# A change to a kernel

A Trainium2 kernel in raw Bass. Each change is traced through the code before it is run; then its result is given, and at the end why.

## The inputs

From the reference program:

~~~python
D_MODEL = 1024
BATCH = 1
SEQ = 512
DEPTH = 1
CHUNK = 64
N_HEADS = 8
HEAD_DIM = 64
D_ATTN = N_HEADS * HEAD_DIM
LEFT_CHUNKS = 8
BAND = (LEFT_CHUNKS + 1) * CHUNK
REL_CLIP = 128
N_REL = 2 * REL_CLIP + 1
D_CONV = D_MODEL // 2
CONV_W = 31
N_BRANCH = 2
D_IN = 2 * D_CONV + 3 * D_ATTN + N_BRANCH * D_MODEL
PEER_HEADS = 8
PEER_NKEYS = 128
PEER_N = PEER_NKEYS * PEER_NKEYS
PEER_DQ = 256
PEER_DH = PEER_DQ // 2
PEER_TOPK = 16
PEER_BLOCK = 128
EPS = 1e-6
NEG_INF = -1e30
kernel_name = 'hybrid_conv_chunkattn_peer_adaln'
_drawn_inputs = setup_inputs
def setup_inputs(seed: int = 0) -> dict:
    key = jax.random.key(seed)
    ks = jax.random.split(key, 24)
    f32 = jnp.float32
    def nrm(k, shape, scale):
        return jax.random.normal(k, shape, f32) * scale
    L, D = DEPTH, D_MODEL
    return {
        'x': nrm(ks[0], (BATCH, SEQ, D), 1.0),
        'c': nrm(ks[1], (BATCH, D), 1.0),
        'w_ada': nrm(ks[2], (L, D, 6 * D), 0.5 * D ** -0.5),
        'b_ada': nrm(ks[3], (L, 6 * D), 0.02),
        'norm1_g': 1.0 + nrm(ks[4], (L, D), 0.1),
        'norm2_g': 1.0 + nrm(ks[5], (L, D), 0.1),
        'w_in': nrm(ks[6], (L, D, D_IN), D ** -0.5),
        'conv_dw': nrm(ks[7], (L, CONV_W, D_CONV), CONV_W ** -0.5),
        'conv_b': nrm(ks[8], (L, D_CONV), 0.02),
        'conv_ln_g': 1.0 + nrm(ks[9], (L, D_CONV), 0.1),
        'conv_ln_b': nrm(ks[10], (L, D_CONV), 0.02),
        'w_conv_out': nrm(ks[11], (L, D_CONV, D), D_CONV ** -0.5),
        'q_norm_g': 1.0 + nrm(ks[12], (L, HEAD_DIM), 0.1),
        'k_norm_g': 1.0 + nrm(ks[13], (L, HEAD_DIM), 0.1),
        'rel_bias': nrm(ks[14], (L, N_HEADS, N_REL), 0.5),
        'w_attn_out': nrm(ks[15], (L, D_ATTN, D), D_ATTN ** -0.5),
        'w_out': nrm(ks[16], (L, D, D), D ** -0.5),
        'peer_wq': nrm(ks[17], (L, D, PEER_HEADS * PEER_DQ), D ** -0.5),
        'peer_keys': nrm(ks[18], (L, PEER_HEADS, 2, PEER_NKEYS, PEER_DH), PEER_DH ** -0.5),
        'peer_u': nrm(ks[19], (L, PEER_N, D), D ** -0.5),
        'peer_v': nrm(ks[20], (L, PEER_N, D), PEER_HEADS ** -0.5),
    }
def setup_inputs(seed=0):
    import zlib
    import numpy as np
    out = dict(_drawn_inputs(seed))
    spreads = {}
    factors = {'b_ada': 4.096,
     'norm1_g': 4.14,
     'norm2_g': 2.697,
     'conv_b': 8.0,
     'conv_ln_g': 4.216,
     'conv_ln_b': 23.077,
     'q_norm_g': 8.0,
     'k_norm_g': 8.0,
     'rel_bias': 4.995}
    for name, (base, spread) in spreads.items():
        noise = np.random.default_rng([zlib.crc32(name.encode()), seed]).standard_normal(out[name].shape)
        drawn = base * np.exp(spread * noise) if base else spread * noise
        out[name] = __import__('jax').numpy.asarray(drawn.astype(out[name].dtype))
    for name, factor in factors.items():
        out[name] = (out[name] * factor).astype(out[name].dtype)
    return out
~~~

## The kernel

This version passes the check below. Parts that the changes do not touch are left out, as marked.

~~~python
from contextlib import ExitStack
import numpy as np
import concourse.bass as bass
from concourse import mybir
ACT = mybir.ActivationFunctionType
ALU = mybir.AluOpType
AX = mybir.AxisListType
F32 = mybir.dt.float32
F32R = mybir.dt.float32r
U32 = mybir.dt.uint32
BF16 = mybir.dt.bfloat16
F16 = mybir.dt.float16
P = 128
T = 512
D = 1024
DC = D // P
TT = T // P
# ... lines 18 to 23 left out
PH = 8
TOPK = 16
NKEY = 128
LOWEST = -3.0e38
MASKED = -1e30
RING = 4
# ... lines 30 to 35 left out
PAR_COLS = _at
GLU0, QK0, V0, MIX0 = 0, 8, 16, 20
GATES_FIRST = 6
MIX = []
# ... lines 40 to 50 left out
TB = 32
# ... lines 52 to 55 left out
assert LAG == 6 and PAIR == 8
ND = T - P
# ... lines 58 to 76 stand in the diff
HB = 8
PARTS = 2
# ... lines 79 to 84 left out
LAP = 4
LAPS = STEPS // LAP
PICKS_LAP = PICKS // LAPS
ROWS = 8
# ... lines 89 to 95 stand in the diff
ADA = 6 * DC
ADA_FIRST = 2 * DC
# ... lines 98 to 104 left out
def block_program(nc, w_front, w_sh, w_ada, c_d, par_d, const_d, selt_d, x_d, toep_d, keys_d, u_d, v_d, u_rows_d, g_d, a_d, x2_d, cond_d, out_d):
    ctx = ExitStack()
    with ctx:
        def sb(name, shape, dt=F32):
            return ctx.enter_context(nc.sbuf_tensor("sb_" + name, shape, dt))
        def sem(name):
            return ctx.enter_context(nc.semaphore(name))
        w_hi = sb("w_hi", [P, RING, 1024], F32R)
# ... lines 113 to 120 stand in the diff
        par = sb("par", [P, PAR_COLS])
        const = sb("const", [P, 5 * P])
# ... lines 123 to 126 left out
        small = sb("small", [P, 160])
        scr = sb("scr", [P, 13952])
        ident = const[:, 0:P]
# ... lines 130 to 135 left out
        def at(off, shape):
            n = int(np.prod(shape))
            v = scr[:, off:off + n]
            if len(shape) == 2:
                return v.rearrange("p (a b) -> p a b", b=shape[1])
            if len(shape) == 3:
                return v.rearrange("p (a b c) -> p a b c", b=shape[1], c=shape[2])
            return v
# ... lines 144 to 181 left out
        ijw = [at(o, [3, P]) for o in (12544, 11008)]
        rank = wat(3456, P).bitcast(BF16).rearrange("p (c k) -> p c k", c=2)
        ranku = wat(3712, 2 * P).bitcast(U32).rearrange("p (c k) -> p c k", c=2)
# ... lines 185 to 193 left out
        rstart, rstart2 = wat(3584, P), wat(3968, P)
# ... lines 195 to 202 left out
        ga = at(11776, [2, ND])
        tiles = [[at((3 * s + k) * 4 * ND, [4 * ND]) for k in range(3)] for s in range(2)]
# ... lines 205 to 211 left out
        idx3 = at(13184, [2, P]).bitcast(U32)
        w3 = at(13440, [P])
        dot8 = at(13568, [2, PICKS_LAP])
# ... lines 215 to 220 stand in the diff
            return rows_b[:, slot, :] if slot < 4 else rows_a[:, slot - 4, :]
        def early_fills(slot):
# ... lines 223 to 232 left out
        bank = [ctx.enter_context(nc.psum_tensor(f"bank{b}", [P, 512], F32)) for b in range(8)]
# ... lines 234 to 237 left out
        UB = bank[4:8]
# ... lines 239 to 258 left out
        old_in = [sem(f"old_in{i}") for i in range(2)]
# ... lines 260 to 262 left out
        gw_out = [sem(f"gw_out{i}") for i in range(2)]
        out_in = [sem(f"out_in{i}") for i in range(2)]
        w_round = sem("w_round")
        w_split = sem("w_split")
        w_used = sem("w_used")
# ... lines 268 to 314 left out
        tk_ok = sem("tk_ok")
        ro_ok = sem("ro_ok")
        te_ok = sem("te_ok")
        ijw_ok = sem("ijw_ok")
        ijt_ok = sem("ijt_ok")
        ijt_cp = sem("ijt_cp")
        hot_ok = sem("hot_ok")
        g_ok = sem("g_ok")
        g_cp = sem("g_cp")
        ge_ok = sem("ge_ok")
# ... lines 325 to 329 left out
        x2_out = sem("x2_out")
# ... lines 331 to 337 left out
        o_sum = sem("o_sum")
        o_cp = [sem(f"o_cp{i}") for i in range(DT)]
# ... lines 340 to 345 stand in the diff
            if n < V0:
                return sq_ok, DC + n - QK0 + 1
            if n < MIX0:
                return v_ok, n - V0 + 1
            if n < WOUT0:
                kind = MIX[n - MIX0]
# ... lines 352 to 355 left out
        def _(sp):
            for i in range(2):
                half = slice(i * DC // 2, (i + 1) * DC // 2)
# ... lines 359 to 388 left out
            with sp.Fori(1, FRONT // RING) as turn:
                for slot in range(RING):
                    load(turn * RING + slot, slot, w_front[bass.ds(turn * RING + slot, 1)]).then_inc(w_in[slot], 16)
            with sp.Fori(0, G_FIRST // RING) as turn:
                for slot in range(RING):
# ... lines 394 to 405 stand in the diff
                if not first:
# ... lines 407 to 416 stand in the diff
                for i in range(2):
                    sp.wait_ge(a_out[i], lap * (16 * LAP // 2) + 16 * LAP // 2)
                sp.dma_start(a_old[s], a_d[bass.ds(lap * LAP, LAP)].rearrange("a p t -> p a t")).then_inc(at_in[s], 16)
            def lap_loads(lap, s, first=False, last=False):
                def unit_load(c, src):
                    slot = (STEP0 + c) % RING
                    load(lap * (3 * LAP) + (STEP0 + c), slot, src).then_inc(w_in[slot], 16)
                for k in range(LAP):
# ... lines 425 to 427 left out
                        old_a(lap + 1, 1 - s, first)
                    if not (last and k == LAP - 1):
# ... lines 430 to 436 stand in the diff
                    if k == (3 if first else 2) and not last:
                        new_g(lap + 1, 1 - s, first)
                    if k == 1 and last:
                        sp.wait_ge(c_mul, 2 * LAP * (LAPS - 1))
                        sp.wait_ge(x2_out, 16)
                        sp.dma_start(xend, x2_d.rearrange("c p t -> p c t")).then_inc(x2_in, 16)
# ... lines 443 to 454 left out
        def _(pool):
# ... lines 456 to 459 left out
            for h in range(HEADS):
# ... lines 461 to 466 left out
                nc.gpsimd.memset(toeps[h % 4][0:CHUNK, T - CHUNK:T], MASKED).then_inc(msk_ok, 1)
            pool.wait_ge(o_ok, HEADS * TT)
            pool.wait_ge(cond_out, 16)
            pool.dma_start(cond2, cond_d.to_broadcast([P, D])).then_inc(cond2_in, 16)
            for n in range(ADA_FIRST, ADA):
                if n >= ADA_FIRST + 2:
                    pool.wait_ge(ada_used, n - 1 - SH_ROW)
# ... lines 474 to 495 stand in the diff
                pool.indirect_dma_start(row(slot), None, v_rows_d if which else u_rows_d,
                                        bass.IndirectOffsetOnAxis(ap=idx3[:, which, k:k + 1], axis=0)
# ... lines 498 to 503 left out
            for step_ in range(STEPS):
                for which in range(2):
                    for k in range(2):
                        pick = 2 * step_ + k + (0 if which else EARLY_DOTS)
                        if pick < PICKS:
# ... lines 509 to 515 stand in the diff
                            n += 1
        def round_unit(act, n, slot):
            act.wait_ge(w_in[slot], 16 * (n // RING + 1) if isinstance(n, int) else n[1])
            nn = n if isinstance(n, int) else n[0]
            if not isinstance(n, int) or n >= RING:
                act.wait_ge(w_used, nn - RING + 1)
            nc.scalar.activation(w_hi[:, slot, :], stage[:, slot, :], ACT.Copy).then_inc(w_round, 1)
        @block.scalar
        def _(act):
# ... lines 525 to 630 left out
            def mix_evac(n):
                kind = MIX[n - MIX0]
# ... lines 633 to 676 left out
            for m in range(DC):
                norm_chunk(m, DC, small[:, 16 + m:17 + m], mod[:, 3 * DC + m:3 * DC + m + 1])
                if m in (5, DC - 1):
                    half = int(m == DC - 1)
                    act.wait_ge(ht_ok, 4 * half + 4)
                    nc.scalar.activation(htok[:, half * 512:half * 512 + 512], XB[half][:, :], ACT.Copy).then_inc(ht_cp, 1)
            def wq_evac(c):
                n = WQ0 + c
                act.wait_ge(w_used, n + 1)
                if c >= 2:
                    act.wait_ge(ks_ok, c - 1)
# ... lines 688 to 693 stand in the diff
                if c >= 1:
# ... lines 695 to 701 left out
            nc.scalar.activation(rank_of.rearrange("p (r c) -> p r c", c=P),
                                 iota16.rearrange("p (r o) -> p r o", o=1).to_broadcast([P, TOPK, P]),
                                 ACT.Copy).then_inc(ro_ok, 1)
            def slab(t, per, b, first=False):
                q = t * per + b
                if not first:
                    k = (b - 1) % 4
# ... lines 709 to 715 stand in the diff
                    act.wait_ge(ge_ok, q)
                    src, dst = ga[:, k % 2, :], a_d[bass.ds(q - 1, 1)].rearrange("a p t -> p (a t)")
                    act.dma_start(dst, src).then_inc(a_out[k % 2], 16)
            def list_copies(tt, pos):
                act.wait_ge(ijt_ok, tt + 1)
                for c in range(3):
                    src = UB[pos][:, c * P:(c + 1) * P]
                    if c < 2:
                        nc.scalar.activation(ijb[:, tt * TURN_BATCHES:(tt + 1) * TURN_BATCHES, c, :],
# ... lines 725 to 734 stand in the diff
                    list_copies(0, (LIST_SLAB + 2) % 4)
# ... lines 736 to 742 stand in the diff
                        s = part % 2
                        if o == 0 and not (first and part < 2):
                            act.wait_ge(gw_out[s], it * (16 * TURN_TOKENS // TB // 2) + 16 * (part // 2))
                        act.wait_ge(g_ok, it * (TURN_TOKENS // 4) + (j + 1))
                        nc.scalar.activation(gb[:, s, :, o:o + 4], bank[j % 4][:, :].rearrange("p (t j) -> p j t", t=4),
                                             ACT.Copy, scale=1.0 / GATE_UNIT).then_inc(g_cp, 1)
# ... lines 749 to 752 left out
            def c_high(idx, pos, unit):
                act.wait_ge(c_mul, idx + 1)
                act.wait_ge(w_used, unit - 3 * LAP + 1)
# ... lines 756 to 762 stand in the diff
                                     ).then_inc(g8_ok, 1)
            c_high(0, 0, STEP0)
            act.wait_ge(row_used, EARLY_DOTS)
            nc.scalar.activation(g3[:, 0:EARLY_DOTS], dot_early, ACT.Gelu).then_inc(g8_ok, AHEAD_LAPS)
            act.wait_ge(a_out[0], 16 * EARLY // 2)
# ... lines 768 to 803 left out
        def _(dve):
            count = {"step": 0}
            def link(ins):
                count["step"] += 1
                ins.then_inc(step, 1)
                dve.wait_ge(step, count["step"])
            def mark(ins):
                count["step"] += 1
                ins.then_inc(step, 1)
                return count["step"]
            def split_unit(n, slot):
                dve.wait_ge(w_round, n + 1)
                nc.vector.tensor_tensor(w_lo[:, slot, :], stage[:, slot, :], w_hi[:, slot, :].bitcast(F32),
                                        ALU.subtract).then_inc(w_split, 1)
# ... lines 818 to 898 left out
            def conv(first, n):
                for k in range(first, min(first + n, CC * TAPS)):
# ... lines 901 to 907 left out
                    else:
                        dve.wait_ge(tap_ok, k - 1)
                        ins = nc.vector.scalar_tensor_tensor(out=y[:, i, :], in0=src, scalar=wt, in1=y[:, i, :],
# ... lines 911 to 1061 left out
            for m in range(DC + 2):
                if m < DC:
                    normal(m)
# ... lines 1065 to 1071 stand in the diff
                for part in range(5):
                    for p in range(2):
# ... lines 1074 to 1089 left out
            def topk_pair(units):
                last = {}
                for u_, (tt, h) in enumerate(units):
                    chains = first_level(tt, h)
                    dve.wait_ge(step, max(chains.values()))
                    for a0, na, nb, off in CAND:
                        a = sv[:, tt, 2 * h, a0:a0 + na].rearrange("p (k o) -> p k o", o=1).to_broadcast([P, na, nb])
                        b = sv[:, tt, 2 * h + 1, 0:nb].rearrange("p (o k) -> p o k", o=1).to_broadcast([P, na, nb])
                        last[u_] = mark(nc.vector.tensor_tensor(cand[:, u_, off:off + na * nb].rearrange(
                            "p (a b) -> p a b", b=nb), a, b, ALU.add))
                for part in range(5):
                    for u_, (tt, h) in enumerate(units):
                        v, ix = top[:, tt, h, :], pos[:, tt, h, :]
                        dve.wait_ge(step, last[u_])
                        if part == 0:
                            ins = nc.vector.max(v[:, 0:8], cand[:, u_, :])
                        elif part == 1:
                            ins = nc.vector.max_index(ix[:, 0:8], v[:, 0:8], cand[:, u_, :])
                        elif part == 2:
                            ins = nc.vector.match_replace(cand2[:, u_, :], v[:, 0:8], cand[:, u_, :], LOWEST)
                        elif part == 3:
                            ins = nc.vector.max(v[:, 8:16], cand2[:, u_, :])
                        else:
                            ins = nc.vector.max_index(ix[:, 8:16], v[:, 8:16], cand2[:, u_, :])
                        last[u_] = mark(ins)
                dve.wait_ge(step, count["step"])
            def below_top(tt):
                link(nc.vector.tensor_copy(small[:, 80 + PH * tt:80 + PH * tt + PH], top[:, tt, :, 0]))
                nc.vector.tensor_tensor(top[:, tt, :, :], top[:, tt, :, :],
                                        small[:, 80 + PH * tt:80 + PH * tt + PH].rearrange(
                                            "p (h o) -> p h o", o=1).to_broadcast([P, PH, TOPK]), ALU.subtract
                                        ).then_inc(tk_ok, 1)
            def indices(tt, piece):
                part, rest = ((0, 0), (0, 1), (0, 2), (0, 3), (1, 2), (1, 3), (2, 2))[piece]
# ... lines 1124 to 1132 left out
                if part == 0 and rest == 1:
# ... lines 1134 to 1137 left out
                    by_pick = rank.rearrange("p c (k h) -> p c h k", h=PH)
                    link(nc.vector.tensor_copy(by_pick[:, 0, :, :], r8.rearrange("p (h k) -> p h k", h=PH)))
                    link(nc.vector.scalar_tensor_tensor(out=rstart, in0=r8, scalar=16.0, in1=rstart, op0=ALU.mult, op1=ALU.min))
# ... lines 1141 to 1148 stand in the diff
                                                 rank_of.rearrange("p (r c) -> p r c", c=P), ALU.is_equal))
                    six = sif.rearrange("p (two r o h) -> p two r o h", two=2, r=TOPK, o=1)[:, part, :, :, :]
# ... lines 1151 to 1197 stand in the diff
                t = wt[:, tt * P:(tt + 1) * P].rearrange("p (n t) -> p n t", t=HB)
                part = [bw[:, tt % 2, :, m, :] for m in range(PARTS)]
                link(nc.vector.tensor_scalar(part[0], t, GATE_UNIT, None, ALU.mult))
# ... lines 1201 to 1203 left out
            def hot_batch(it, n, first):
                s = n % 2
                if not (first and n < 2):
                    dve.wait_ge(g_ok, it * (TURN_TOKENS // 4) + 2 * (n - 1))
# ... lines 1208 to 1233 left out
            def c_low(idx, pos):
                dve.wait_ge(c_hi, idx + 1)
                nc.vector.tensor_tensor(mix_lo[:, pos % C_RING, 0:ND], cf[:, pos % 2, :],
                                        mix_hi[:, pos % C_RING, 0:ND].bitcast(F32), ALU.subtract).then_inc(c_lo, 1)
            def old_product(idx, pos, turns, s, k):
                dve.wait_ge(old_in[s], turns * 16)
                dve.wait_ge(at_in[s], turns * 16)
                c_product(idx, pos, a_old[s][:, k, :], g_old[s][:, :, k, :])
            def new_product(idx, pos, turns, s, k, gelus):
                dve.wait_ge(new_in[s], turns * 16)
# ... lines 1244 to 1261 stand in the diff
                split_unit(FRONT + G_LAST + b + 2, (FRONT + G_LAST + b + 2) % RING)
                if b < EARLY_DOTS:
# ... lines 1264 to 1268 left out
            def lap_ops(j, off, dots=True, last=False):
# ... lines 1270 to 1274 left out
                def add(k):
# ... lines 1276 to 1330 left out
        def _(pe):
# ... lines 1332 to 1338 left out
            def product(out, slot, dcs, rhs_hi, rhs_lo, col0=0, inside=None):
                for i, dc in enumerate(dcs):
                    if inside is not None and i == len(dcs) // 2:
                        inside()
                    w = slice(col0 + dc * P, col0 + (dc + 1) * P)
                    nc.tensor.matmul(out, w_hi[:, slot, w], rhs_hi[:, dc, :], start=(i == 0), stop=False)
                    nc.tensor.matmul(out, w_hi[:, slot, w], rhs_lo[:, dc, :], start=False, stop=False)
                    last = nc.tensor.matmul(out, w_lo[:, slot, w], rhs_hi[:, dc, :], start=False,
                                            stop=(i == len(dcs) - 1))
                return last
# ... lines 1349 to 1520 left out
            def mix_unit(n):
                kind = MIX[n - MIX0]
# ... lines 1523 to 1569 left out
            for m in range(DC + 2):
                if m < DC:
# ... lines 1572 to 1582 stand in the diff
            pe.wait_ge(sc_ok, 2 * PH)
            def slab(t, per, b):
                q = t * per + b
                pe.wait_ge(w_split, q + (FRONT + 1))
                if isinstance(q, int) and q < 4:
# ... lines 1588 to 1599 stand in the diff
                        nc.tensor.matmul(UB[(q + 2) % 4][:, c * P:(c + 1) * P], eights[:, c, r, :], ident16,
                                         start=(r == 0), stop=(r == TOPK // 2 - 1))
                nc.tensor.transpose(UB[(q + 2) % 4][:, 2 * P:3 * P], ijw[tt % 2][:, 2, :], ident).then_inc(ijt_ok, 1)
# ... lines 1603 to 1605 left out
            for q in range(LIST_SLAB // 4 * 4, G_FIRST + 1):
                if q == LIST_SLAB + 2:
                    pe.wait_ge(ijt_cp, 3)
                if q < G_FIRST:
                    slab(0, 4, q)
                if q == LIST_SLAB:
# ... lines 1612 to 1621 stand in the diff
                        if t % 4 == 0 and not (first and j < 4):
                            pe.wait_ge(g_cp, it * (TURN_TOKENS // 4) + (j - 3))
                        if t % HB == 0:
                            pe.wait_ge(hot_ok, it * TURN_BATCHES + n + 1)
# ... lines 1626 to 1630 left out
                        if t % 4 == 3:
                            last.then_inc(g_ok, 1)
            for it in range(G_TURNS):
                g_turn(it, it == 0)
            for q in range(G_LAST, EARLY):
                slab(0, 4, q)
# ... lines 1637 to 1643 stand in the diff
                    out, t = bank[half * DT + tt][:, :], slice(tt * P, (tt + 1) * P)
                    nc.tensor.matmul(out, mix_hi[:, c, t], w_hi[:, slot, w], start=first, stop=False)
# ... lines 1646 to 1650 left out
            def v_slab(n, slot, idx, c, first=False):
                pe.wait_ge(w_split, n + 1)
# ... lines 1653 to 1662 left out
            def last_slabs(n, slots, idx, c):
# ... lines 1664 to 1684 left out
                    turned_tile(m, 2).then_inc(t3_ok, 1)
# ... lines 1686 to 1692 stand in the diff
                    idx, n = lap * (2 * LAP) + 2 * k, lap * (3 * LAP) + (STEP0 + 3 * k)
# ... lines 1694 to 1705 left out
def layouts(i):
# ... lines 1707 to 1719 left out
    for kind in MIX:
# ... lines 1721 to 1724 left out
    par = np.concatenate([cols(w["b_ada"][0]), cols(w["norm1_g"][0]), cols(w["norm2_g"][0]), dw,
                          cols(w["conv_b"][0]), cols(w["conv_ln_g"][0]), cols(w["conv_ln_b"][0]),
                          np.tile(w["q_norm_g"][0], 2)[:, None], np.tile(w["k_norm_g"][0], 2)[:, None]], axis=1)
    const = np.zeros((P, 5 * P), np.float32)
    const[:, 0:P] = np.eye(P)
    const[:, P:2 * P] = np.arange(P)
    for part in range(2):
        const[0:64, 2 * P + 32 * part + 6] = 1.0
# ... lines 1733 to 1738 stand in the diff
            r = 64 * (m % 2) + 32 * part + m // 2 * 2
# ... lines 1740 to 1752 left out
def kernel(**inputs):
    import concourse.bacc as bacc
    from concourse.bass_utils import run_bass_kernel_spmd
# ... lines 1756 to 1762 stand in the diff
    cond_d = nc.dram_tensor("cond_scratch", (1, D), F32, kind="Internal").ap()
    block_program(nc, *aps, g_d, a_d, x2_d, cond_d, out_d)
    r = run_bass_kernel_spmd(nc, [{f"{k}_dram": a for k, a in arrays.items()}], core_ids=[0])
    return np.ascontiguousarray(r.results[0]["out_dram"].reshape(1, D, T).transpose(0, 2, 1))
~~~

## The check

Each version is built for the chip and then run in the instruction-level simulator with its race detector on. The run must end, and the outputs must be finite and agree with the reference within bounds. A version can fail by a data race, a semaphore race, a deadlock, NaN or inf, wrong values, a read of memory that it has not written, or a refusal by the build. The simulator fills memory that was never written with NaN and refuses most reads of bytes that still belong to an earlier tile.

## Change 1, to the kernel above

~~~diff
--- before.py
+++ after.py
@@ -58,19 +58,31 @@
 DT = ND // P
 GT = DT
 PICKS = PH * TOPK
+NS = 32
+NU = ND - NS
+GROUPS = P // NS
+SPICKS = PICKS // GROUPS
+ST = DT - 1
+ORDER = (ST, 0, 1, GT)
+LISTS_BEFORE = {ST: 0, 0: 0, 1: 1, GT: 2}
+S_ROWS = 6
 EARLY = 64
 STEPS = SLABS - EARLY
 CAND = ((0, 1, 16, 0), (1, 3, 8, 16), (4, 12, 4, 40))
 CANDS = 88
-EXP_SLAB = 15
+EXP_SLAB = 19
+EXP_FIRST = 8
 POOL_SLABS = 16
-LIST_SLAB = 18
-LIST_UNIT = 9
-PIECE_UNITS = (0, 1, 3, 4, 6, 7, 8)
-G_FIRST = 20
-G_UNITS = 12
+POOL_PARTS = 4
+LIST_SLAB = 22
+LIST_UNIT = 13
+PIECE_UNITS = ((1, 3, 5, 7, 9, 11, 12), (6, 8, 9, 10, 11, 13, 14))
+G_FIRST = 24
+G_UNITS = 16
 TURN_TOKENS = 4 * TB
-G_TURNS = ND // TURN_TOKENS
+G_TURNS = DT - 1
+DOT_UNITS = 22
+WEIGHT_UNIT = 26
 G_LAST = G_FIRST + G_TURNS * G_UNITS
 POOL_FIRST, POOL_LAST = WQ0 + 2, FRONT + POOL_SLABS
 assert G_LAST <= EARLY - 8 and G_UNITS % RING == 0
@@ -89,7 +101,7 @@
 AHEAD_LAPS = 1
 EARLY_DOTS = AHEAD_LAPS * PICKS_LAP
 DOT_LAPS = LAPS - AHEAD_LAPS
-assert TURN_TOKENS == P and G_FIRST + 2 == POOL_SLABS + 6
+assert TURN_TOKENS == P and G_FIRST + 2 == POOL_SLABS + 10
 EARLY_ROWS = (1, 2, 3)
 assert DOT_LAPS % 2 == 1
 C_RING = 8
@@ -113,8 +125,10 @@
         w_lo = sb("w_lo", [P, RING, 1024], F32R)
         act_hi = sb("act_hi", [P, DC, T], F32R)
         act_lo = sb("act_lo", [P, DC, T], F32R)
+        mix_at = nc.sbuf_base
         mix_hi = sb("mix_hi", [P, DC, T], F32R)
         mix_lo = sb("mix_lo", [P, DC, T], F32R)
+        spare = nc.alloc_sbuf_tensor_at("sb_spare", [P, 2 * DC * T], F32, offset=mix_at)
         stage = sb("stage", [P, RING, 1024])
         x = sb("x", [P, DC, T])
         wide = sb("wide", [P, DC, T])
@@ -215,6 +229,15 @@
         w8 = at(13584, [PICKS_LAP])
         dot_early = at(13592, [EARLY_DOTS])
         g3 = at(13696, [P])
+        s_row = [spare[:, k * D:(k + 1) * D] for k in range(S_ROWS)]
+        s_h = spare[:, 6144:6144 + D]
+        m_list = spare[:, 7168:7168 + 3 * PICKS].rearrange("p (c k) -> p c k", c=3)
+        s_list = spare[:, 7552:7552 + 3 * SPICKS].rearrange("p (c k) -> p c k", c=3)
+        s_dot = spare[:, 7648:7648 + SPICKS]
+        s_gelu = spare[:, 7680:7680 + SPICKS]
+        s_w = spare[:, 7712:7712 + SPICKS]
+        zeros = at(4096, [4 * P])
+        place = const[:, 3 * P + 16:3 * P + 17]
         xend = at(0, [DC, T])
         oend = at(3 * 4 * ND, [DT, 1024])
         def row(slot):
@@ -340,6 +363,19 @@
         i2_ok = sem("i2_ok")
         t3_ok = sem("t3_ok")
         fin_ok = sem("fin_ok")
+        gz_ok = sem("gz_ok")
+        gz_in = sem("gz_in")
+        one_ok = sem("one_ok")
+        ht2_ok = sem("ht2_ok")
+        hs_cp = sem("hs_cp")
+        st_ok = sem("st_ok")
+        sl_in = sem("sl_in")
+        d_out = sem("d_out")
+        s_out = sem("s_out")
+        sg_in = [sem(f"sg_in{i}") for i in range(S_ROWS)]
+        s_used = sem("s_used")
+        sd_ok = sem("sd_ok")
+        sw_ok = sem("sw_ok")
         def sums_read(n):
             if n < QK0:
                 return (sig_ok if n % 2 == 0 else u_ok), n // 2 + 1
@@ -394,12 +430,12 @@
                     load(turn * RING + (FRONT + slot), slot, u_d[bass.ds(turn * RING + slot, 1)]).then_inc(w_in[slot], 16)
             def gate_write(part):
                 sp.wait_ge(g_cp, (part + 1) * (TB // 4))
-                sp.dma_start(g_d[:, :, part:part + 1, :].rearrange("a p n m -> p a (n m)"),
+                sp.dma_start(g_d[:, :, part:part + 1, :].rearrange("p a n m -> p a (n m)"),
                              gb[:, part % 2, :, :].rearrange("p (a b) t -> p a (b t)", b=4)).then_inc(gw_out[part % 2], 16)
             for q in range(G_FIRST, EARLY):
                 load(FRONT + q, q % RING, u_d[q:q + 1]).then_inc(w_in[q % RING], 16)
                 part, rest = divmod(q - 6 - G_FIRST, G_UNITS * TB // TURN_TOKENS)
-                if q >= G_FIRST + 6 and rest == 2 and part < ND // TB:
+                if q >= G_FIRST + 6 and rest == 2 and part < G_TURNS * TURN_TOKENS // TB:
                     gate_write(part)
             load(FUSED, FUSED % RING, u_d[EARLY:EARLY + 1]).then_inc(w_in[FUSED % RING], 16)
             def tile_free(lap, first):
@@ -407,10 +443,10 @@
                     sp.wait_ge(c_mul, lap * (2 * LAP) - 2 * LAP)
             def old_g(lap, s, first=False):
                 tile_free(lap, first)
-                sp.dma_start(tiles[s][0], g_d[bass.ds(lap, 1)].rearrange("a p n m -> p (a n m)")).then_inc(old_in[s], 16)
+                sp.dma_start(tiles[s][0], g_d[:, bass.ds(lap, 1)].rearrange("p a n m -> p (a n m)")).then_inc(old_in[s], 16)
             def new_g(lap, s, first=False):
                 tile_free(lap, first)
-                sp.dma_start(tiles[s][1], g_d[bass.ds(lap + EARLY // LAP, 1)].rearrange("a p n m -> p (a n m)")
+                sp.dma_start(tiles[s][1], g_d[:, bass.ds(lap + EARLY // LAP, 1)].rearrange("p a n m -> p (a n m)")
                              ).then_inc(new_in[s], 16)
             def old_a(lap, s, first=False):
                 tile_free(lap, first)
@@ -430,7 +466,9 @@
                         unit_load(3 * k + 1, u_d[bass.ds(lap * LAP + (EARLY + 1 + k), 1)])
                     if first and k == 0:
                         for i in range(2):
-                            sp.wait_ge(gw_out[i], 16 * ND // TB // 2)
+                            sp.wait_ge(gw_out[i], 16 * G_TURNS * TURN_TOKENS // TB // 2)
+                        sp.wait_ge(d_out, 16 * PICKS)
+                        sp.wait_ge(s_out, 16 * SPICKS)
                         old_g(0, 0, True)
                         old_a(0, 0, True)
                         new_g(0, 0, True)
@@ -474,22 +512,67 @@
                 pool.dma_start(ada2[:, n % 2, :], w_ada[n - SH_ROW]).then_inc(ada2_in[n % 2], 16)
             pool.wait_ge(m_ok, DC)
             pool.dma_start(keys[:, :, :], keys_d).then_inc(keys_in, 16)
+            nc.gpsimd.memset(zeros, 0.0).then_inc(gz_ok, 1)
+            pool.wait_ge(gz_ok, 1)
+            for k in range(4):
+                pool.dma_start(g_d[:, 8 * k:8 * k + 8, 4 * ST:4 * DT, :].rearrange("p a n m -> p a (n m)"),
+                               zeros.rearrange("p (o m) -> p o m", o=1).to_broadcast([P, 8, 4 * P])).then_inc(gz_in, 16)
             def split_unit(n, slot):
                 pool.wait_ge(w_round, n + 1)
                 if isinstance(n, int):
                     pool.wait_ge(w_split, n)
                 else:
                     pool.nop(nofuse=True)
-                nc.gpsimd.tensor_tensor(w_lo[:, slot, :], stage[:, slot, :], w_hi[:, slot, :].bitcast(F32),
-                                        ALU.subtract).then_inc(w_split, 1)
+                for k in range(POOL_PARTS):
+                    part = slice(k * D // POOL_PARTS, (k + 1) * D // POOL_PARTS)
+                    last = nc.gpsimd.tensor_tensor(w_lo[:, slot, part], stage[:, slot, part], w_hi[:, slot, part].bitcast(F32),
+                                                   ALU.subtract)
+                last.then_inc(w_split, 1)
             for n in range(POOL_FIRST, WQ0 + 4):
                 split_unit(n, n % RING)
             pool.wait_ge(a_pre, 2 * DC)
             pool.dma_start(x2_d.rearrange("c p t -> p c t"), x[:, :, :]).then_inc(x2_out, 16)
+            nc.gpsimd.memset(ga[:, :, NU:ND], 1.0).then_inc(one_ok, 1)
             with pool.Fori(WQ0 // RING + 1, POOL_LAST // RING) as turn:
                 for slot in range(RING):
                     split_unit(turn * RING + slot, slot)
             pool.wait_ge(x2_out, 16)
+            g_flat = g_d.rearrange("p a n m -> (p a n m)").rearrange("(r o) -> r o", o=1)
+            def dense_add(h, r):
+                k = r * PH + h
+                pool.indirect_dma_start(g_flat, bass.IndirectOffsetOnAxis(ap=m_list.bitcast(U32)[0:P - NS, 1, k:k + 1], axis=0),
+                                        m_list[0:P - NS, 2, k:k + 1], None, compute_op=ALU.add).then_inc(d_out, 16)
+            def sparse_add(h, r):
+                k = r * PH + h
+                pool.indirect_dma_start(g_flat, bass.IndirectOffsetOnAxis(ap=s_list.bitcast(U32)[:, 1, k:k + 1], axis=0),
+                                        s_w[:, k:k + 1], None, compute_op=ALU.add).then_inc(s_out, 16)
+            def sparse_gather(k):
+                if k >= S_ROWS:
+                    pool.wait_ge(s_used, k - S_ROWS + 1)
+                pool.indirect_dma_start(s_row[k % S_ROWS], None, u_rows_d,
+                                        bass.IndirectOffsetOnAxis(ap=s_list.bitcast(U32)[:, 0, k:k + 1], axis=0)
+                                        ).then_inc(sg_in[k % S_ROWS], 16)
+            pool.wait_ge(st_ok, 1)
+            for g in range(GROUPS):
+                pool.dma_start(s_list[g * NS:(g + 1) * NS, :, :],
+                               m_list[P - NS:P, :, g * SPICKS:(g + 1) * SPICKS]).then_inc(sl_in, 16)
+            pool.wait_ge(gz_in, 64)
+            for h in range(PH):
+                if h:
+                    if h == 1:
+                        pool.wait_ge(sl_in, 16 * GROUPS)
+                    for k in range((h - 1) * 5, min(h * 5, SPICKS)):
+                        sparse_gather(k)
+                    pool.wait_ge(d_out, 16 * TOPK * h)
+                for r in range(TOPK):
+                    dense_add(h, r)
+            assert (PH - 1) * 5 >= SPICKS
+            pool.wait_ge(sw_ok, 1)
+            for h in range(PH):
+                if h:
+                    pool.wait_ge(s_out, 16 * SPICKS // PH * h)
+                for r in range(SPICKS // PH):
+                    sparse_add(h, r)
             pool.wait_ge(idx_ok, 1)
             v_rows_d = v_d.rearrange("j i d -> (j i) d")
             def gather(slot, which, k):
@@ -509,7 +592,7 @@
                             if n >= ROWS:
                                 pool.wait_ge(row_used, EARLY_DOTS + n - ROWS + 1)
                             elif n == 0:
-                                pool.wait_ge(g_ok, ND // 4)
+                                pool.wait_ge(g_ok, G_TURNS * P // 4)
                             elif n == 1:
                                 pool.wait_ge(row_used, EARLY_DOTS)
                             gather(n % ROWS, which, pick)
@@ -688,6 +771,8 @@
                 nc.scalar.activation(qf[:, c % 2, :], UB[n % 4][:, :], ACT.Copy).then_inc(qf_ok, 1)
             def ks_evac(c):
                 act.wait_ge(ks_ok, c + 1)
+                if c == 0:
+                    act.wait_ge(gz_in, 64)
                 nc.scalar.activation(scores[:, :, c, :], XB[c % 2][:, :].rearrange("p (t k) -> p t k", t=TT),
                                      ACT.Copy).then_inc(sc_ok, 1)
             for c in range(2 * PH):
@@ -709,7 +794,7 @@
                     act.wait_ge(w_used, q + FRONT)
                     if not isinstance(q, int) or q >= 3:
                         act.wait_ge(a_out[k % 2], (t * (per // 2) + (b - 1) // 2) * 16)
-                    nc.scalar.activation(ga[:, k % 2, :], UB[k][:, 0:ND], ACT.Gelu).then_inc(ge_ok, 1)
+                    nc.scalar.activation(ga[:, k % 2, 0:NU], UB[k][:, 0:NU], ACT.Gelu).then_inc(ge_ok, 1)
                 turns = t * (per // 4) + (FRONT // RING + 1 + (b + 3) // 4)
                 round_unit(act, (q + (FRONT + 3), turns * 16), (b + 3) % RING)
                 if not first:
@@ -725,10 +810,11 @@
                                              src.rearrange("p (n t) -> p n t", t=HB), ACT.Copy).then_inc(ijt_cp, 1)
                     else:
                         nc.scalar.activation(wt[:, tt * P:(tt + 1) * P], src, ACT.Copy).then_inc(ijt_cp, 1)
+            act.wait_ge(one_ok, 1)
             for q in range(G_FIRST):
                 slab(0, 4, q, q == 0)
-                for tt in range(TT if q == EXP_SLAB else 0):
-                    act.wait_ge(tk_ok, tt + 1)
+                for tt in ORDER[:1] if q == EXP_FIRST else ORDER[1:] if q == EXP_SLAB else ():
+                    act.wait_ge(tk_ok, ORDER.index(tt) + 1)
                     v = top[:, tt, :, :].rearrange("p h k -> p (h k)")
                     nc.scalar.activation(v, v, ACT.Exp).then_inc(te_ok, 1)
                 if q - 1 == LIST_SLAB:
@@ -736,7 +822,10 @@
             def g_turn(it, first):
                 for b in range(G_UNITS):
                     slab(it, G_UNITS, G_FIRST + b)
-                    if b == LIST_UNIT + 1 and it + 1 < DT:
+                    if it * G_UNITS + b == WEIGHT_UNIT - 1:
+                        act.wait_ge(s_used, SPICKS)
+                        nc.scalar.activation(s_gelu, s_dot, ACT.Gelu).then_inc(sd_ok, 1)
+                    if b == LIST_UNIT + 1 and it + 1 < G_TURNS:
                         list_copies(it + 1, (G_FIRST + LIST_UNIT + 2) % 4)
                     for j in [2 * n + k for n in share(TURN_BATCHES, b) for k in range(2)]:
                         part, o = divmod(4 * j, TB)
@@ -756,7 +845,7 @@
                 nc.scalar.activation(mix_hi[:, pos % C_RING, 0:ND], cf[:, pos % 2, :], ACT.Copy).then_inc(c_hi, 1)
             def gelu_new(q, par, unit):
                 act.wait_ge(w_used, unit + 1)
-                nc.scalar.activation(ga[:, par, :], bank[6 + par][:, 0:ND], ACT.Gelu).then_inc(ge_ok, 1)
+                nc.scalar.activation(ga[:, par, 0:NU], bank[6 + par][:, 0:NU], ACT.Gelu).then_inc(ge_ok, 1)
             def gelu_dots(lap, par):
                 act.wait_ge(row_used, lap_used(lap) + (2 * PICKS_LAP - 2))
                 nc.scalar.activation(g3[:, bass.ds(lap * PICKS_LAP + EARLY_DOTS, PICKS_LAP)], dot8[:, par, :], ACT.Gelu
@@ -1065,7 +1154,7 @@
                 if m >= 2:
                     lo_part(act_lo[:, m - 2, :], wide[:, m - 2, :], act_hi[:, m - 2, :])
             def first_level(tt, h):
-                if h == 0 and tt == 0:
+                if h == 0 and tt == ORDER[0]:
                     dve.wait_ge(a_lo, lo)
                 dve.wait_ge(sc_ok, 2 * h + 2)
                 last = {}
@@ -1141,8 +1230,8 @@
                     link(nc.vector.tensor_tensor(rstart, rstart, rstart2, ALU.min))
                     link(nc.vector.tensor_tensor(by_pick[:, 1, :, :], rp.rearrange("p (h k) -> p h k", h=PH),
                                                  rstart.rearrange("p (h k) -> p h k", h=PH), ALU.subtract))
-                    if tt >= 2:
-                        dve.wait_ge(ijt_ok, tt - 1)
+                    if LISTS_BEFORE[tt]:
+                        dve.wait_ge(ijt_ok, LISTS_BEFORE[tt])
                 if part < 2 and rest == 2:
                     link(nc.vector.tensor_tensor(rank_eq.rearrange("p (r c) -> p r c", c=P),
                                                  rank[:, part:part + 1, :].to_broadcast([P, TOPK, P]),
@@ -1151,47 +1240,69 @@
                     by_head = rank_eq.rearrange("p (r k h) -> p r k h", r=TOPK, k=TOPK)
                     link(nc.vector.tensor_tensor(by_head, by_head, six.to_broadcast([P, TOPK, TOPK, PH]), ALU.mult))
                 if part < 2 and rest == 3:
-                    if tt >= 1 and part == 0:
-                        dve.wait_ge(ijt_ok, tt)
+                    if LISTS_BEFORE[tt] and part == 0:
+                        dve.wait_ge(ijt_ok, LISTS_BEFORE[tt])
                     sums = eights[:, part, :, :].rearrange("p r k -> p (r k)")
                     link(nc.vector.tensor_tensor(sums, rank_eq[:, 0:8 * P], rank_eq[:, 8 * P:16 * P], ALU.add))
-                    if tt == GT:
+                    if tt in (ST, GT):
                         for n in (4, 2):
                             link(nc.vector.tensor_tensor(sums[:, 0:n * P], sums[:, 0:n * P],
                                                          sums[:, n * P:2 * n * P], ALU.add))
                         link(nc.vector.tensor_tensor(ijw[tt % 2][:, part, :], sums[:, 0:P], sums[:, P:2 * P], ALU.add))
                 if part == 2:
-                    dve.wait_ge(te_ok, tt + 1)
+                    dve.wait_ge(te_ok, ORDER.index(tt) + 1)
                     e = top[:, tt, :, :]
                     link(nc.vector.tensor_reduce(small[:, 64:72], e, AX.X, ALU.add))
                     link(nc.vector.reciprocal(small[:, 72:80], small[:, 64:72]))
                     nc.vector.tensor_tensor(ijw[tt % 2][:, 2, :].rearrange("p (k h) -> p h k", h=PH), e,
                                             small[:, 72:80].rearrange("p (h o) -> p h o", o=1).to_broadcast(
                                                 [P, PH, TOPK]), ALU.mult).then_inc(ijw_ok, 1)
-                    dve.wait_ge(ijw_ok, tt + 1)
+                    dve.wait_ge(ijw_ok, ORDER.index(tt) + 1)
+                    i3, j3 = ijw[tt % 2][:, 0, :], ijw[tt % 2][:, 1, :]
+                    if tt == ST:
+                        link(nc.vector.tensor_copy(ranku[:, 0, :], j3))
+                        mark(nc.vector.scalar_tensor_tensor(out=m_list.bitcast(U32)[:, 0, :], in0=i3, scalar=float(NKEY),
+                                                            in1=j3, op0=ALU.mult, op1=ALU.add))
+                        link(nc.vector.tensor_scalar(ranku[:, 1, :], ranku[:, 0, :], 2, None, ALU.logical_shift_right))
+                        mark(nc.vector.tensor_scalar(rstart, j3, float(TB), place, ALU.mult, ALU.add))
+                        link(nc.vector.tensor_copy(rstart2, ranku[:, 1, :]))
+                        link(nc.vector.scalar_tensor_tensor(out=rstart, in0=rstart2, scalar=float(4 * ND - 4 * TB),
+                                                            in1=rstart, op0=ALU.mult, op1=ALU.add))
+                        mark(nc.vector.scalar_tensor_tensor(out=m_list.bitcast(U32)[:, 1, :], in0=i3, scalar=float(NKEY * ND),
+                                                            in1=rstart, op0=ALU.mult, op1=ALU.add))
+                        link(nc.vector.tensor_copy(m_list[:, 2, :], ijw[tt % 2][:, 2, :]))
+                        nc.vector.memset(small[:, 60:61], 0.0).then_inc(st_ok, 1)
                     if tt == GT:
-                        i3, j3 = ijw[tt % 2][:, 0, :], ijw[tt % 2][:, 1, :]
                         mark(nc.vector.scalar_tensor_tensor(out=idx3[:, 0, :], in0=i3, scalar=float(NKEY),
                                                             in1=j3, op0=ALU.mult, op1=ALU.add))
                         mark(nc.vector.scalar_tensor_tensor(out=idx3[:, 1, :], in0=j3, scalar=float(NKEY),
                                                             in1=i3, op0=ALU.mult, op1=ALU.add))
                         link(nc.vector.tensor_copy(w3, ijw[tt % 2][:, 2, :]))
                         nc.vector.memset(small[:, 61:62], 0.0).then_inc(idx_ok, 1)
+            for half in range(2):
+                dve.wait_ge(ht2_ok, DC // 2 * (half + 1))
+                nc.vector.tensor_copy(s_h[:, half * 512:half * 512 + 512], UB[2 + half][:, :]).then_inc(hs_cp, 1)
             for h in range(PH):
-                topk_pair([(0, h), (1, h)])
+                topk_pair([(ST, h), (0, h)])
                 if h % 2:
-                    topk_pair([(2, h - 1), (2, h)])
+                    topk_pair([(1, h - 1), (1, h)])
+            below_top(ST)
+            dve.wait_ge(ro_ok, 1)
+            dve.wait_ge(x2_out, 16)
+            for piece in range(7):
+                indices(ST, piece)
+            dve.wait_ge(w_split, POOL_LAST)
             for h in range(0, PH, 2):
                 topk_pair([(GT, h), (GT, h + 1)])
-            for tt in range(TT):
+                for n in (POOL_LAST + h, POOL_LAST + h + 1):
+                    split_unit(n, n % RING)
+            for tt in ORDER[1:]:
                 below_top(tt)
-            dve.wait_ge(ro_ok, 1)
-            dve.wait_ge(w_split, POOL_LAST)
-            dve.wait_ge(x2_out, 16)
             link(nc.vector.tensor_copy(ident16, ident))
             for piece in range(7):
-                if piece % 2 == 0:
-                    split_unit(POOL_LAST + piece // 2, (POOL_LAST + piece // 2) % RING)
+                if piece in (2, 5):
+                    n = POOL_LAST + PH + (piece == 5)
+                    split_unit(n, n % RING)
                 indices(0, piece)
             def weight_parts(tt):
                 dve.wait_ge(ijt_cp, 3 * tt + 3)
@@ -1244,18 +1355,30 @@
                 dve.wait_ge(ge_ok, gelus)
                 c_product(idx, pos, ga[:, k % 2, :], g_new[s][:, :, k, :])
             dve.wait_ge(ht_cp, 2)
+            dve.wait_ge(hs_cp, 2)
             def early_dot(g):
                 dot(EARLY_ROWS[g % 3], g // 3 + 1, dot_early[:, g:g + 1])
+            def sparse_dot(k):
+                dve.wait_ge(sg_in[k % S_ROWS], 16 * (k // S_ROWS + 1))
+                nc.vector.tensor_tensor_reduce(s_row[k % S_ROWS], s_row[k % S_ROWS], s_h, 1.0, 0.0, ALU.mult, ALU.add,
+                                               s_dot[:, k:k + 1]).then_inc(s_used, 1)
+            def sparse_weights():
+                dve.wait_ge(sd_ok, 1)
+                dve.wait_ge(sl_in, 16 * GROUPS)
+                nc.vector.tensor_tensor(s_w, s_list[:, 2, :], s_gelu, ALU.mult).then_inc(sw_ok, 1)
             def g_turn(it, first):
                 weight_parts(it)
                 for b in range(G_UNITS):
                     split_unit(it * G_UNITS + (FRONT + G_FIRST + b + 2), (FRONT + G_FIRST + b + 2) % RING)
                     for n in share(TURN_BATCHES, b):
                         hot_batch(it, n, first)
-                    if b in PIECE_UNITS:
-                        indices(it + 1, PIECE_UNITS.index(b))
-            for n in (4, 5):
-                split_unit(POOL_LAST + n, (POOL_LAST + n) % RING)
+                    u_ = it * G_UNITS + b
+                    for k in range(min(u_ * SPICKS // DOT_UNITS, SPICKS), min((u_ + 1) * SPICKS // DOT_UNITS, SPICKS)):
+                        sparse_dot(k)
+                    if u_ == WEIGHT_UNIT:
+                        sparse_weights()
+                    if b in PIECE_UNITS[it]:
+                        indices((1, GT)[it], PIECE_UNITS[it].index(b))
             for it in range(G_TURNS):
                 g_turn(it, it == 0)
             for b in range(EARLY - G_LAST):
@@ -1572,11 +1695,17 @@
                     pe.wait_ge(a_pre, DC + m + 1)
                     nc.tensor.transpose(XB[m // 4][:, m % 4 * P:(m % 4 + 1) * P], wide[:, m, GT * P:(GT + 1) * P],
                                         ident).then_inc(ht_ok, 1)
+                    for g in range(GROUPS):
+                        last = nc.tensor.matmul(UB[2 + m // 4][g * NS:(g + 1) * NS, m % 4 * P:(m % 4 + 1) * P],
+                                                wide[:, m, NU:ND], ident, start=True, stop=True)
+                    last.then_inc(ht2_ok, 1)
                 if m >= 2:
                     chunk(WQ0, 2, m - 2, h2_lo)
             pe.wait_ge(keys_in, 16)
             key_scores(0)
             for c in range(2, 2 * PH):
+                if c == 2:
+                    pe.wait_ge(hs_cp, 2)
                 unit(WQ0 + c)
                 key_scores(c - 1)
             key_scores(2 * PH - 1)
@@ -1588,12 +1717,12 @@
                     pe.wait_ge(*sums_read(FRONT - 4 + q))
                 else:
                     pe.wait_ge(ge_ok, q - 3)
-                product(UB[b % 4][:, 0:ND], b % RING, range(DC), act_hi[:, :, 0:ND], act_lo[:, :, 0:ND]
+                product(UB[b % 4][:, 0:NU], b % RING, range(DC), act_hi[:, :, 0:NU], act_lo[:, :, 0:NU]
                         ).then_inc(w_used, 1)
             for q in range(4):
                 slab(0, 4, q)
             def lists(tt, q):
-                pe.wait_ge(ijw_ok, tt + 1)
+                pe.wait_ge(ijw_ok, ORDER.index(tt) + 1)
                 pe.wait_ge(ge_ok, q - 1)
                 for c in range(2):
                     for r in range(TOPK // 2):
@@ -1612,10 +1741,10 @@
                     lists(0, q)
             def g_turn(it, first):
                 for b in range(G_UNITS):
-                    if b == LIST_UNIT + 2 and it + 1 < DT:
+                    if b == LIST_UNIT + 2 and it + 1 < G_TURNS:
                         pe.wait_ge(ijt_cp, 3 * it + 6)
                     slab(it, G_UNITS, G_FIRST + b)
-                    if b == LIST_UNIT and it + 1 < DT:
+                    if b == LIST_UNIT and it + 1 < G_TURNS:
                         lists(it + 1, it * G_UNITS + G_FIRST + b)
                     for t in [n * HB + k for n in share(TURN_BATCHES, b) for k in range(HB)]:
                         j, n = t // 4, t // HB
@@ -1637,7 +1766,7 @@
             def new_slab(n, slot, par, gelus):
                 pe.wait_ge(w_split, n + 1)
                 pe.wait_ge(ge_ok, gelus)
-                product(bank[6 + par][:, 0:ND], slot, range(DC), act_hi[:, :, 0:ND], act_lo[:, :, 0:ND]).then_inc(w_used, 1)
+                product(bank[6 + par][:, 0:NU], slot, range(DC), act_hi[:, :, 0:NU], act_lo[:, :, 0:NU]).then_inc(w_used, 1)
             def v_half(slot, c, half, first=False, final=False):
                 w = slice(half * 512, half * 512 + 512)
                 for tt in range(DT):
@@ -1686,7 +1815,7 @@
                 for m in range(DC // 2 + 2, DC):
                     turned_out(m)
             new_slab(FUSED, FUSED % RING, 0, EARLY - 1)
-            pe.wait_ge(g_cp, ND // 4)
+            pe.wait_ge(g_cp, G_TURNS * P // 4)
             def lap_ops(j, off, first=False, last=False):
                 lap = j * 2 + off
                 for k in range(LAP):
@@ -1733,6 +1862,7 @@
         const[64:128, 2 * P + 32 * part + 7] = 1.0
     const[:, 3 * P:3 * P + 16] = np.arange(16)
     const[:, 4 * P:5 * P] = -np.arange(P)
+    const[:, 3 * P + 16] = ST * 4 * P + np.arange(P) // TB * P + np.arange(P) % TB
     selt = np.zeros((P, 8 * P), np.float32)
     for m in range(8):
         for part in range(2):
@@ -1756,7 +1886,7 @@
     arrays = layouts(inputs)
     nc = bacc.Bacc("TRN2", target_bir_lowering=False, num_devices=1)
     aps = [nc.dram_tensor(f"{k}_dram", a.shape, F32, kind="ExternalInput").ap() for k, a in arrays.items()]
-    g_d = nc.dram_tensor("g_scratch", (NKEY // 4, P, ND // TB, 4 * TB), F32, kind="Internal").ap()
+    g_d = nc.dram_tensor("g_scratch", (P, NKEY // 4, ND // TB, 4 * TB), F32, kind="Internal").ap()
     a_d = nc.dram_tensor("a_scratch", (EARLY, P, ND), F32, kind="Internal").ap()
     x2_d = nc.dram_tensor("x2_scratch", (DC, P, T), F32, kind="Internal").ap()
     out_d = nc.dram_tensor("out_dram", (DC, P, T), F32, kind="ExternalOutput").ap()
~~~

### Trace

1. Hunks in order.
- Constants: NS=32, NU=352, ST=2, ORDER=(2,0,1,3), EXP_FIRST=8, EXP_SLAB 15→19, LIST_SLAB 18→22, G_FIRST 20→24, G_UNITS 12→16, G_TURNS 3→2, new PIECE_UNITS.
- `spare` aliases mix_hi and mix_lo. New views are s_row, s_h, m_list, s_list, s_dot, s_gelu, s_w, zeros and place.
- Thirteen semaphore names are added.
- SP: g_d becomes partition-major, gate writes shrink to 8 parts, and d_out/s_out waits are added.
- Pool: zero fill of g_d, splits cut in four, ones in ga, scatter-adds, gathers.
- ACT: gz_in wait, gelu over NU columns, Exp placed at slabs 8 and 19, gelu of s_dot.
- DVE: s_h copies, top-k reordered, splits of POOL_LAST+h and +h+1 moved into the GT top-k loop, index arithmetic for ST, sparse dots.
- PE: 32-token transposes into UB[2] and UB[3], slabs of 352 columns, ORDER-based waits.
- Host: place column, g_d shape.

2. Scatter address. g_d is (128, 32, 12, 128), so the flat index is i*49152 + (j>>2)*1536 + part*128 + (j&3)*32 + t. The code forms j*32 + place, adds (j>>2)*(1536-128), then i*NKEY*ND = i*49152. Since j*32 = (j>>2)*128 + (j&3)*32, the sum agrees. `place` = 2*512 + (p//32)*128 + p%32, which gives parts 8 to 11. The largest value is below 6.3 million, under 2^24, so fp32 holds it exactly. The address is right.

3. Do accumulating DMAs touch the same element while in flight? Sixteen picks of one head are distinct for a token, and the tokens of one DMA are distinct. Heads are separated by `pool.wait_ge(d_out, 16 * TOPK * h)`. Sparse adds use four DMAs per head with `16 * SPICKS // PH * h` = 64h. Group g holds picks 32g..32g+31, and pick index mod 8 is the head, so the same argument holds. The zero fill lands before the first add by `pool.wait_ge(gz_in, 64)`.

4. PSUM for s_h. UB[2] and UB[3] are written by PE, copied by DVE after ht2_ok 4 and 8, and `if c == 2: pe.wait_ge(hs_cp, 2)` stands before the next wq unit, whose bank by `UB[n % 4]` is 2 if WQ0 is a multiple of 4 (its definition is left out; `Fori(WQ0 // RING + 1, ...)` suits that). Each of the four outputs starts at a 32-partition boundary and nothing there accumulates over several matmuls, so clearing bits does no harm.

5. Aliasing of `spare`. s_h is elements 6144 to 7167 and the lists follow up to 7744, under 8192. The next lap data comes through SP, which waits `d_out, 16 * PICKS` and `s_out, 16 * SPICKS`. c_high needs c_mul, which needs old_in, so s_row and s_w are finished with by then.

6. Unit counters. After ACT finishes `slab(0, 4, q)` it has rounded unit FRONT+q+3, by `round_unit(act, (q + (FRONT + 3), turns * 16), (b + 3) % RING)`. Units are rounded in order with one increment each, so w_round then equals FRONT+q+4. First trip q=0: unit FRONT+3, w_round FRONT+4. At q=13: unit FRONT+16, which is POOL_LAST. At q=19: unit FRONT+22, w_round FRONT+23. At q=20: unit FRONT+23, w_round FRONT+24.

7. Does Pool cover its share? Its Fori ends before POOL_LAST//RING, so it splits up to FRONT+15. DVE passes `dve.wait_ge(w_split, POOL_LAST)` once ACT has run slab 12. ACT's earlier stop at q=8 needs tk_ok 1, given by `below_top(ST)`. That precedes any DVE split in this phase and needs only scores. te_ok 1 then serves `indices(ST, 6)`. This first exchange clears.

8. DVE next runs `for h in range(0, PH, 2)`: top-k of GT, then `for n in (POOL_LAST + h, POOL_LAST + h + 1): split_unit(n, n % RING)`.
- h=0: FRONT+16 and 17, rounded in ACT slabs 13 and 14.
- h=2: FRONT+18 and 19, slabs 15 and 16.
- h=4: FRONT+20 and 21, slabs 17 and 18.
- h=6: FRONT+22 and 23, slabs 19 and 20.

Each has `dve.wait_ge(w_round, n + 1)`, so the last requires w_round ≥ FRONT+24, which slab 20 supplies.

9. Can ACT reach slab 20? The loop body is slab(q), then for q == EXP_SLAB = 19 the tiles ORDER[1:] = (0,1,3) with `act.wait_ge(tk_ok, ORDER.index(tt) + 1)`: values 2, 3, 4. ACT therefore holds at tk_ok ≥ 2 with w_round = FRONT+23. tk_ok stands at 1 from ST. The increments to 2, 3 and 4 come from `for tt in ORDER[1:]: below_top(tt)`, which follows the whole h loop on DVE. DVE is held inside h=6 at w_round ≥ FRONT+24. ACT waits for DVE and DVE waits for ACT.

10. Could something else break the cycle? The printed incrementer of w_round is round_unit on ACT, and the printed incrementer of tk_ok is below_top on DVE. A spare extra w_round increment before the slabs would shift every split wait by one unit; lines 695 to 701 are left out, but the slot (b+3)%RING together with unit FRONT+q+3 fixes the sequence. The earlier arrangement avoided this: every below_top ran before the splits from POOL_LAST, with EXP_SLAB 15. Here seven of the eight splits fit and the eighth is one slab too late. No timing changes this.

11. PE and the others at that moment. PE can run slabs 19 to 22 at most as splits allow; its slab 20 needs ge_ok ≥ 17, present. Slab 22 has its split, but `pe.wait_ge(ge_ok, q - 3)` at 22 asks 19, which ACT gave in slab 19. Slab 23 needs the missing split. Pool waits in the sparse gathers for s_used ≥ 1, which DVE never reaches. Nothing frees ACT or DVE.

12. Remaining places. PIECE_UNITS has seven entries per turn. Lists for tile 1 wait ijw_ok 3 after its last piece at b=12. LISTS_BEFORE[3]=2 protects ijw[1] and eights. Sparse dots end at u_=21, before ACT's s_used wait at 25 and DVE's sd_ok wait at 26. Split numbering meets the turns at POOL_LAST+10 = FRONT+26. The placements of cand, scores and rank_eq are left out, so overlap with the early `indices(ST)` stays undecided.

13. Weighing. The address arithmetic, accumulate ordering and aliasing hold as printed. The crossing of `w_round ≥ FRONT+24` on DVE with `tk_ok ≥ 2` on ACT after slab 19 is certain on every schedule and comes before any sparse dot, output or lap. The forecast is a run that stops there with all engines waiting.

Verdict before the run: it deadlocks (chance of passing: 4 in 100).

### Result

The version deadlocked.

~~~text
DeadlockException: Deadlock detected!
simulate(): machine quiescent with 20 timeline(s) still parked — deadlock:
  core 0 I-10372: parked on SemWait { wait: SyncWait { sync_type: semaphore, id: 201, ant_name: Some("ijw_ok"), wait_mode: sem_ge_imm, wait_value: Some(2), wait_reg: None }, receive_overhead_ns: 12 }
  core 0 I-188: parked on SemWait { wait: SyncWait { sync_type: semaphore, id: 149, ant_name: Some("w_split"), wait_mode: sem_ge_imm, wait_value: Some(92), wait_reg: None }, receive_overhead_ns: 0 }
  core 0 I-3339: parked on SemWait { wait: SyncWait { sync_type: semaphore, id: 198, ant_name: Some("tk_ok"), wait_mode: sem_ge_imm, wait_value: Some(2), wait_reg: None }, receive_overhead_ns: 8 }
  core 0 I-6480: parked on SemWait { wait: SyncWait { sync_type: semaphore, id: 148, ant_name: Some("w_round"), wait_mode: sem_ge_imm, wait_value: Some(92), wait_reg: None }, receive_overhead_ns: 7 }
[cut]
~~~

## Trying a fix

Steps 8 to 10 found this. `w_round` 92 is FRONT+24, so FRONT is 68 and the parked split is unit FRONT+23; `tk_ok` 2 is ACT's hold after slab `EXP_SLAB` = 19. Slab 20 must round that unit before ACT waits, so EXP_SLAB must be 20.

~~~diff
--- before.py
+++ after.py
@@ -71,5 +71,5 @@
 CAND = ((0, 1, 16, 0), (1, 3, 8, 16), (4, 12, 4, 40))
 CANDS = 88
-EXP_SLAB = 19
+EXP_SLAB = 20
 EXP_FIRST = 8
 POOL_SLABS = 16
~~~

Slab 20 needs only w_used FRONT+20, which PE slab 19 supplies, and brings w_round to FRONT+24 before the tk_ok wait. The DVE then ends its loop, below_top gives 2 to 4, and the splits at pieces 2 and 5 need slabs 21 and 22, before lists(0, 22). No count or space changes. The remaining risk is a second fault so far hidden, above all an overlap of early indices(ST) with scores still needed for GT. Chance of passing: 70 in 100.

The patched version passed the check.

The run ended and passed, so the cycle is gone and no second fault stopped the check; the patched version was not run on a chip. The patch cures the fault. It gives up only the earlier place of the Exp for three tiles.

"EXP_SLAB must be 20" is too strong: moving the last split behind `below_top` would also break the cycle. "needs only w_used" is false: slab 20 also waits on `a_out` and `w_in`.

## Why change 1 failed

The rule is that of two in-order instruction streams: they deadlock when each waits for a count that the other supplies only after the wait at which it now stands. Before change 1 every `below_top` preceded the splits from POOL_LAST, so no `tk_ok` wait on ACT depended on them.

A chip would hang too: the Trainium skill's page "Debugging Trainium Hangs" names unsatisfiable semaphore waits as a cause of hangs, and no timing breaks this cycle.

The trace in hindsight. The forecast was right. Step 9 decided it, with the slab table of step 8.

Step 11 is right that "Slab 23 needs the missing split", but it misses PE's first obstacle. After slab 22 PE already meets `pe.wait_ge(ijw_ok, ORDER.index(tt) + 1)` in `lists(0, 22)`, value 2, and the message shows that wait parked. The cycle is unaffected.

The result settles step 10's doubt: no extra `w_round` increment in left-out lines freed the DVE. Steps 4, 10 and 12 leaned on left-out lines. The patched version differs only in `EXP_SLAB`, so the overlap left open in step 12 did not fail the check.

To carry over. When unit splits move ahead of the instructions that release another engine, compute the highest count those splits wait for, and check that the other engine reaches it before its own wait on that release.
